# A change to a kernel

A Trainium2 kernel in raw Bass. Each change is traced through the code before it is run; then its result is given, and at the end why.

## The inputs

From the reference program:

~~~python
D_MODEL = 2048
BATCH = 1
SEQ = 512
DEPTH = 1
DEC_BATCH = 8
DEC_SEQ = 1
PAST_LEN = 512
PAGE_SIZE = 128
ATTN_HEADS = 8
ATTN_HEAD_DIM = 128
IDX_HEADS = 16
IDX_HEAD_DIM = 64
TOPK_MAX = 256
Q_BLOCK = 128
RET_HEADS = 8
RET_DK = 128
RET_DV = 128
RET_CHUNK = 128
ROPE_BASE = 10000.0
D_FF = 4 * D_MODEL
EPS = 1e-6
MIX_WIDTH = ATTN_HEADS * ATTN_HEAD_DIM + RET_HEADS * RET_DV
PROJ_SPLITS = (ATTN_HEADS * ATTN_HEAD_DIM, ATTN_HEAD_DIM, ATTN_HEAD_DIM,
               IDX_HEADS * IDX_HEAD_DIM, IDX_HEAD_DIM, IDX_HEADS,
               RET_HEADS * RET_DK, RET_HEADS * RET_DK, RET_HEADS * RET_DV, RET_HEADS * RET_DV)
PROJ_WIDTH = sum(PROJ_SPLITS)
kernel_name = 'dsa_retention_parallel_hybrid_step'
_drawn_inputs = setup_inputs
def setup_inputs(seed: int = 0) -> dict:
    key = jax.random.key(seed)
    ks = jax.random.split(key, 17)
    n_pages = PAST_LEN // PAGE_SIZE
    used = DEC_BATCH * n_pages
    n_pool = used + max(1, used // 4)
    f32 = jnp.float32
    gamma = 1.0 - jnp.exp2(-5.0 - jnp.arange(RET_HEADS, dtype=f32))
    ret_std = jnp.sqrt(1.0 / (1.0 - gamma ** 2)) * (RET_DK ** -0.5)
    page_table = jax.random.permutation(ks[6], n_pool)[:used].reshape(DEC_BATCH, n_pages).astype(jnp.int32)
    return {
        'x_prompt': jax.random.normal(ks[0], (BATCH, SEQ, D_MODEL), f32),
        'x_sample': jax.random.normal(ks[1], (DEC_BATCH, DEC_SEQ, D_MODEL), f32),
        'cache_k': jax.random.normal(ks[2], (n_pool, PAGE_SIZE, ATTN_HEAD_DIM), f32),
        'cache_v': jax.random.normal(ks[3], (n_pool, PAGE_SIZE, ATTN_HEAD_DIM), f32),
        'cache_idx_k': jax.random.normal(ks[4], (n_pool, PAGE_SIZE, IDX_HEAD_DIM), f32),
        'state_ret': jax.random.normal(ks[5], (DEC_BATCH, RET_HEADS, RET_DK, RET_DV), f32) * ret_std[None, :, None, None],
        'page_table': page_table,
        'norm1_g': 1.0 + 0.02 * jax.random.normal(ks[7], (D_MODEL,), f32),
        'w_in': jax.random.normal(ks[8], (D_MODEL, PROJ_WIDTH), f32) * (D_MODEL ** -0.5),
        'idx_k_norm_g': 1.0 + 0.02 * jax.random.normal(ks[9], (IDX_HEAD_DIM,), f32),
        'idx_k_norm_b': 0.02 * jax.random.normal(ks[10], (IDX_HEAD_DIM,), f32),
        'w_out': jax.random.normal(ks[11], (MIX_WIDTH, D_MODEL), f32) * (MIX_WIDTH ** -0.5),
        'norm2_g': 1.0 + 0.02 * jax.random.normal(ks[12], (D_MODEL,), f32),
        'w_up': jax.random.normal(ks[13], (D_MODEL, D_FF), f32) * (D_MODEL ** -0.5),
        'w_down': jax.random.normal(ks[14], (D_FF, D_MODEL), f32) * (D_FF ** -0.5),
        'final_norm_g': 1.0 + 0.02 * jax.random.normal(ks[15], (D_MODEL,), f32),
    }
def setup_inputs(seed=0):
    import zlib
    import numpy as np
    out = dict(_drawn_inputs(seed))
    spreads = {}
    factors = {'norm2_g': 3.364, 'final_norm_g': 2.733}
    for name, (base, spread) in spreads.items():
        noise = np.random.default_rng([zlib.crc32(name.encode()), seed]).standard_normal(out[name].shape)
        drawn = base * np.exp(spread * noise) if base else spread * noise
        out[name] = __import__('jax').numpy.asarray(drawn.astype(out[name].dtype))
    for name, factor in factors.items():
        out[name] = (out[name] * factor).astype(out[name].dtype)
    return out
~~~

## The kernel

This version passes the check below. Parts that the changes do not touch are left out, as marked.

~~~python
from contextlib import ExitStack, contextmanager
import concourse.bass as bass
from concourse import mybir
P = 128
D = 2048
KT = D // P
NP_, NS = 512, 8
T = NP_ + NS
HT = T // 2
QB = NP_ // P
NH = 8
IH, ID = 16, 64
TOPK = 128
PAGES = 4
CL = PAGES * P
CW = CL + 2
DFF = 4 * D
CH = 8
NCHUNK = DFF // (CH * P)
EPS = 1e-6
MASKED = -1e30
TAKEN = -3.0e38
OFF_QA, OFF_KA, OFF_VA, OFF_QI = 0, 1024, 1152, 1280
OFF_KI, OFF_QR, OFF_KR, OFF_VR, OFF_GR = 2304, 2384, 3408, 4432, 5456
KIWI = ID + IH
RING = 4
TILE_QI, TILE_QA, TILE_HEAD, TILE_OUT, TILE_MLP = 3, 11, 19, 51, 67
TAKEN0 = 2
UNITS = 2 * TILE_MLP + NCHUNK * (2 * CH + KT)
F32, F32R, BF16, I32 = mybir.dt.float32, mybir.dt.float32r, mybir.dt.bfloat16, mybir.dt.int32
ALU = mybir.AluOpType
ACT = mybir.ActivationFunctionType
X = mybir.AxisListType.X
def unit_of(tile):
    return 2 * tile
class Chain:
    def __init__(self, eng, sem):
        self.eng, self.sem, self.n, self.at = eng, sem, 0, 0
    def __call__(self, ins):
        ins.then_inc(self.sem, 1)
        self.n += 1
        self.eng.wait_ge(self.sem, self.at + self.n)
    @contextmanager
    def loop(self, count, per):
        at, n = self.at, self.n
        with self.eng.Fori(0, count) as i:
            self.at, self.n = at + i * per, n
            yield i
            assert self.n - n == per, f"{self.n - n} steps in a round, not {per}"
        self.at, self.n = at, n + count * per
def build(nc, x_prompt, x_sample, cache_k, cache_v, cache_idx_k, state_ret, page_table, norm1_g, w_in,
# ... lines 52 to 54 left out
    with ctx:
        BASE = 16512
        def at(name, offset, shape, dt=F32):
            return nc.alloc_sbuf_tensor_at(name, shape, dt, offset=BASE + offset)
        def sem(name):
            return ctx.enter_context(nc.semaphore(name))
        a_hi = at("a_hi", 0, [P, KT, T], F32R)
        a_lo = at("a_lo", 33280, [P, KT, T], F32R)
        w_raw = at("w_raw", 66560, [P, 2, 8, P])
        w_hi = at("w_hi", 74752, [P, RING, 8, P], F32R)
        w_lo = at("w_lo", 91136, [P, RING, 8, P], F32R)
        M0 = 107520
        mix = at("mix", M0, [P, KT, T])
# ... lines 68 to 73 left out
        xr = at("xr", R0, [P, KT, T])
# ... lines 75 to 85 left out
        rq = at("rq", R0, [P, T])
        rk = at("rk", R0 + 2080, [P, T])
        rv = at("rv", R0 + 4160, [P, T])
        rg = at("rg", R0 + 6240, [P, T])
        dh = at("dh", R0 + 8320, [P, NP_])
        ro = at("ro", R0 + 10368, [P, T])
        rs = at("rs", R0 + 12448, [P, NS, P])
# ... lines 93 to 101 left out
        const, ones, gcol, rb, kt, vtok, vs, kit, wi, am, st, pt_i = small.values()
# ... lines 103 to 124 left out
        sd_h = at("sd_h", H0, [P, 1280])
        pt_h = at("pt_h", H0 + 5120, [P, 1280])
        vbd = at("vbd", H0 + 5120, [NS, NS, P])
        ktok = at("ktok", H0 + 10240, [P, QB, P])
        rst = at("rst", H0 + 10240, [P, P])
        ks_tok = at("ks_tok", H0 + 12288, [NS, P])
        vtok_r = at("vtok_r", H0 + 12800, [P, QB, P])
        vs_tok = at("vs_tok", H0 + 14848, [NS, P])
        qc = at("qc", H0 + 15360, [P, NP_])
        t2 = at("t2", H0 + 17408, [P, T])
# ... lines 135 to 147 left out
        G = ctx.enter_context(nc.psum_tensor("product", [P, 4, 512], F32))
        B = ctx.enter_context(nc.psum_tensor("banks", [P, 4, 512], F32))
        def pair(p, rows=P):
            return G[0:rows, 2 * p:2 * p + 2, 0:HT]
        def halves(x):
            return x.rearrange("p (a b) -> p a b", a=2)
        def one(i):
            return bass.ds(i, 1)
        def row(x, i):
            return x[:, one(i), :].rearrange("p o n -> p (o n)")
        QOFF = [0, 128, 384, 768]
        KOFF = [0, 512, 896, 1152]
        xt_dram = nc.dram_tensor("x_transposed", (P, KT * T), F32).ap()
        s_raw = [sem(f"weights_loaded_{u}") for u in range(2)]
        s_hi, s_lo, s_used = sem("weights_hi"), sem("weights_lo"), sem("weights_used")
        s_evac = sem("tile_taken")
# ... lines 164 to 183 left out
                "head_exp", "head_p", "decay_loaded", "state_loaded", "prompt_state_stored",
                "sample_state_stored", "ret_v", "values_diagonal", "ret_squared", "gate_tanh",
                "ret_sqrt", "head_done"))
        (s_t1h, s_t1, s_xb, s_n2, s_n2m, s_n2v, s_n2s, s_rb2, s_t2h, s_t2, s_b, s_nf, s_nfm, s_nfv, s_nfs, s_yt,
         s_yx, s_ye, s_out, s_chain) = (
            sem(n) for n in (
                "mixed_hi", "mixed_lo", "x_back", "sum2", "sum2_spread", "var2", "sqrt2", "rms2_ready", "h2_hi",
                "h2_lo", "hidden_ready", "sumf", "sumf_spread", "varf", "sqrtf", "y_scaled", "y_turned",
                "y_taken", "y_stored", "vector_step"))
        block = ctx.enter_context(nc.Block())
        @block.sync
        def _(sp):
            def load_unit(slot, n, src, cols=P):
                if not isinstance(n, int) or n >= 2:
                    sp.wait_ge(s_lo, n - 1)
                sp.dma_start(w_raw[:, slot, :, 0:cols], src.rearrange("(k p) c -> p k c", p=P)).then_inc(s_raw[slot], 16)
            def rows(w, half, col, cols=P):
                return w[half * 1024:half * 1024 + 1024, bass.ds(col, cols)]
            sp.dma_start(pt_i[:, :], page_table.rearrange("b j -> (b j)")[None, :]).then_inc(s_pt, 16)
# ... lines 203 to 227 left out
                    load_unit(u % 2, unit_of(TILE_QA) + 4 * i + u, rows(w_in, u % 2, OFF_QA + 256 * i + P * (u // 2)))
            with sp.Fori(0, NH) as i:
                for u in range(8):
                    off = (OFF_QR, OFF_KR, OFF_VR, OFF_GR)[u // 2]
                    load_unit(u % 2, unit_of(TILE_HEAD) + 8 * i + u, rows(w_in, u % 2, off + P * i))
                    if u == 2:
                        sp.wait_ge(s_head, i + 1)
                        sp.dma_start(dh[:, :], decay[one(i), :, :].rearrange("a p n -> (a p) n")).then_inc(s_dh, 16)
                        sp.wait_ge(s_rso, 16 * i + 16)
                        sp.dma_start(rs[:, :, :], state_ret[:, one(i), :, :].rearrange("b a d e -> d (b a) e")
                                     ).then_inc(s_rs, 16)
                sp.wait_ge(s_xd, 24 * i + TAKEN0 + 19)
                sp.dma_start(rs_p[0, one(i), :, :].rearrange("a d e -> (a d) e"), rst[:, :]).then_inc(s_rst, 16)
                sp.wait_ge(s_xd, 24 * i + TAKEN0 + 21)
                sp.dma_start(rs_s[:, one(i), :, :].rearrange("b a d e -> d (b a) e"), rs[:, :, :]).then_inc(s_rso, 16)
            with sp.Fori(0, KT // 2) as i:
                for u in range(4):
                    load_unit(u % 2, unit_of(TILE_OUT) + 4 * i + u, rows(w_out, u % 2, 256 * i + P * (u // 2)))
# ... lines 246 to 254 left out
            sp.wait_ge(s_kvo, 64)
            sp.wait_ge(s_rst, 16 * NH + 16)
            sp.wait_ge(s_rso, 16 * NH + 16)
            sp.wait_ge(s_out, 16 * 5)
        @block.gpsimd
        def _(pool):
            def low(n, slot, raw, cols=P):
                pool.wait_ge(s_hi, n + 1)
                pool.wait_ge(s_raw[raw], 16 * (n // 2 + 1) if isinstance(n, int) else 0)
                nc.gpsimd.tensor_tensor(w_lo[:, slot, :, 0:cols], w_raw[:, raw, :, 0:cols],
                                        w_hi[:, slot, :, 0:cols].bitcast(F32), ALU.subtract).then_inc(s_lo, 1)
            for n in range(6):
                low(n, n % RING, n % 2, KIWI if n >= 4 else P)
            with pool.Fori(0, (UNITS - 6) // RING) as i:
                for u in range(RING):
                    n = 6 + 4 * i + u
                    slot, raw = (6 + u) % RING, u % 2
                    pool.wait_ge(s_hi, n + 1)
                    pool.wait_ge(s_raw[raw], 16 * (2 * i + 3 + u // 2 + 1))
                    nc.gpsimd.tensor_tensor(w_lo[:, slot, :, :], w_raw[:, raw, :, :],
                                            w_hi[:, slot, :, :].bitcast(F32), ALU.subtract).then_inc(s_lo, 1)
        @block.tensor
        def _(pe):
            def unit(n, slot, hi, lo, out, first, last, k0=0, cols=P, ready=None, ready_at=0):
                pe.wait_ge(s_lo, n + 1)
                for k in range(8):
                    if ready is not None:
                        pe.wait_ge(ready, ready_at + k0 + k + 1)
                    for part, (w, a) in enumerate(((w_hi, hi), (w_hi, lo), (w_lo, hi))):
                        for half in range(2):
                            last_mm = nc.tensor.matmul(
                                out[:, half, :], w[:, slot, k, 0:cols], a[:, k0 + k, half * HT:(half + 1) * HT],
                                start=(first and k == 0 and part == 0), stop=(last and k == 7 and part == 2))
                return last_mm
            def tile(m, m_static, n, base_unit, cols=P, ready=None, between=None):
                out = pair(m_static % 2)[0:cols]
                if m_static >= 2:
                    pe.wait_ge(s_evac, m - 1)
                a = unit(n, base_unit % RING, a_hi, a_lo, out, True, False, 0, cols, ready)
                a.then_inc(s_used, 1)
                if between:
                    between()
                b = unit(n + 1, (base_unit + 1) % RING, a_hi, a_lo, out, False, True, 8, cols, ready)
                b.then_inc(s_used, 1)
            def turn(out, x, n):
                return nc.tensor.transpose(out, x, ident[0:n, 0:n])
            def mm(out, lhsT, rhs, start=True, stop=True):
                return nc.tensor.matmul(out, lhsT, rhs, start=start, stop=stop, skip_group_check=True)
# ... lines 303 to 417 left out
            last.then_inc(s_so, 1)
            pe.wait_ge(s_head, 1)
            with pe.Fori(0, NH) as i:
                m0, n0 = TILE_HEAD + 4 * i, unit_of(TILE_HEAD) + 8 * i
                e0 = 24 * i
                def head_tile(u, between=None):
                    tile(m0 + u, TILE_HEAD + u, n0 + 2 * u, unit_of(TILE_HEAD) + 2 * u, between=between)
                def fill(e):
                    pe.wait_ge(s_xd, e0 + TAKEN0 + max(e - 3, 0))
                    return e % 4
                head_tile(0)
                pe.wait_ge(s_qc, i + 1)
                for b in range(QB):
                    x = fill(b)
                    mm(B[:, x, 0:P * (b + 1)], qc[:, b * P:(b + 1) * P], kt[:, 0:P * (b + 1)]).then_inc(s_xp, 1)
                head_tile(1)
                pe.wait_ge(s_pn, i + 1)
                for k in range(QB):
                    x = fill(4 + k)
                    for b in range(k, QB):
                        last = turn(B[:, x, (b - k) * P:(b - k + 1) * P],
                                    p_h[:, QOFF[b] + k * P:QOFF[b] + (k + 1) * P], P)
                    last.then_inc(s_xp, 1)
                pe.wait_ge(s_rk, i + 1)
                for k in range(QB):
                    x = fill(8 + k)
                    mm(B[:, x, 0:NP_ - k * P], rk[:, k * P:(k + 1) * P], rq[:, k * P:NP_]).then_inc(s_xp, 1)
                x = fill(12)
                for k in range(QB):
                    last = mm(B[:, x, k * P:NP_], vtok[:, k, :], pt_h[:, KOFF[k]:KOFF[k] + NP_ - k * P],
                              start=(k == 0), stop=(k == QB - 1))
                last.then_inc(s_xp, 1)
                x = fill(13)
                for k in range(QB):
                    last = turn(B[:, x, k * P:(k + 1) * P], rk[:, k * P:(k + 1) * P], P)
                last.then_inc(s_xp, 1)
                turn(B[0:NS, fill(14), 0:P], rk[:, NP_:T], P).then_inc(s_xp, 1)
                head_tile(2)
                pe.wait_ge(s_evac, m0 + 3)
                x = fill(15)
                for k in range(QB):
                    last = turn(B[:, x, k * P:(k + 1) * P], rv[:, k * P:(k + 1) * P], P)
                last.then_inc(s_xp, 1)
                turn(B[0:NS, fill(16), 0:P], rv[:, NP_:T], P).then_inc(s_xp, 1)
                x = fill(17)
                pe.wait_ge(s_xd, e0 + TAKEN0 + 16)
                for k in range(QB):
                    last = mm(B[:, x, k * P:NP_], vtok_r[:, k, :], sd_h[:, KOFF[k]:KOFF[k] + NP_ - k * P],
                              start=(k == 0), stop=(k == QB - 1))
                last.then_inc(s_xp, 1)
                x = fill(18)
                for k in range(QB):
                    last = mm(B[:, x, 0:P], ktok[:, k, :], vtok_r[:, k, :], start=(k == 0), stop=(k == QB - 1))
                last.then_inc(s_xp, 1)
                pe.wait_ge(s_vbd, i + 1)
                for j in range(2):
                    x = fill(19 + j)
                    mm(B[:, x, :], ks_tok[:, :], vbd[:, 4 * j:4 * j + 4, :]).then_inc(s_xp, 1)
                def sample_output():
                    x = fill(21)
                    pe.wait_ge(s_xd, e0 + TAKEN0 + 21)
                    for b in range(NS):
                        last = mm(B[:, x, b:b + 1], rs[:, b, :], rq[:, NP_ + b:NP_ + b + 1])
                    last.then_inc(s_xp, 1)
                head_tile(3, between=sample_output)
                pe.wait_ge(s_sq, 2 * i + 2)
                for half in range(2):
                    mm(B[:, fill(22 + half), 0:HT], ones[:, :], rv[:, half * HT:(half + 1) * HT]).then_inc(s_xp, 1)
            with pe.Fori(0, KT // 2) as i:
                for u in range(2):
                    tile(TILE_OUT + 2 * i + u, TILE_OUT + u, unit_of(TILE_OUT) + 4 * i + 2 * u,
                         unit_of(TILE_OUT) + 2 * u, ready=s_t1)
            pe.wait_ge(s_n2, KT + 1)
            for half in range(2):
                last = mm(B[:, half, 0:HT], ones[:, :], ssum[:, half * HT:(half + 1) * HT])
            last.then_inc(s_n2m, 1)
            with pe.Fori(0, NCHUNK) as c:
                m0, n0 = TILE_MLP + 24 * c, unit_of(TILE_MLP) + 32 * c
# ... lines 496 to 521 left out
        def _(act):
            def high(n, slot, raw, cols=P, first=False):
                act.wait_ge(s_raw[raw], 16 * (n // 2 + 1) if isinstance(n, int) else n)
                if not first:
                    act.wait_ge(s_used, n - 3)
                nc.scalar.copy(w_hi[:, slot, :, 0:cols], w_raw[:, raw, :, 0:cols]).then_inc(s_hi, 1)
            def high_at(base, four_i, u):
                act.wait_ge(s_raw[u % 2], 8 * four_i + 16 * ((base + u) // 2 + 1))
                act.wait_ge(s_used, four_i + base + u - 3)
                nc.scalar.copy(w_hi[:, (base + u) % RING, :, :], w_raw[:, u % 2, :, :]).then_inc(s_hi, 1)
            def act_fn(out, in_, fn, **kw):
                return nc.scalar.activation(out, in_, fn, **kw)
# ... lines 534 to 598 left out
            for b in range(NS):
# ... lines 600 to 602 left out
                nc.scalar.copy(kt_b[:, b % 2, 0:CL], B[:, b % 2, :])
                nc.scalar.copy(kt_b[:, b % 2, CL:CL + 1], kt[:, NP_ + b:NP_ + b + 1]).then_inc(s_ak, 1)
            act.wait_ge(s_nms, 1)
            act_fn(p_s[:, :], p_s[:, :], ACT.Exp, bias=st[0:64, 42:43], accum_out=st[0:64, 43:44]).then_inc(s_exps, 1)
            with act.Fori(0, NH) as i:
                base, i8 = unit_of(TILE_HEAD) + 2, 8 * i
                def swap(m, done):
                    act.wait_ge(s_used, 2 * m + 2)
                    p = m_pair
                    nc.scalar.copy(t2[0:64, :].rearrange("p (a b) -> p a b", a=2), G[64:128, 2 * p:2 * p + 2, 0:HT])
                    nc.scalar.copy(t2[64:128, :].rearrange("p (a b) -> p a b", a=2), G[0:64, 2 * p:2 * p + 2, 0:HT]
                                   ).then_inc(s_swap, 1)
                high_at(base, i8, 0)
                high_at(base, i8, 1)
                act.wait_ge(s_head, i + 1)
                m_pair = TILE_HEAD % 2
                swap(TILE_HEAD + 4 * i, 0)
                for b in range(QB):
                    act.wait_ge(s_nm, 4 * i + b + 1)
                    n = slice(QOFF[b], QOFF[b] + P * (b + 1))
                    act_fn(p_h[:, n], p_h[:, n], ACT.Exp, bias=st[:, 25 + b:26 + b],
                           accum_out=st[:, 29 + b:30 + b]).then_inc(s_exp, 1)
                high_at(base, i8, 2)
                high_at(base, i8, 3)
                act.wait_ge(s_rq, i + 1)
                m_pair = (TILE_HEAD + 1) % 2
                swap(TILE_HEAD + 1 + 4 * i, 1)
                high_at(base, i8, 4)
                high_at(base, i8, 5)
                act.wait_ge(s_xd, 24 * i + TAKEN0 + 18)
                act_fn(rv[:, 0:NP_], ro[:, 0:NP_], ACT.Square).then_inc(s_sq, 1)
                high_at(base, i8, 6)
                high_at(base, i8, 7)
                act.wait_ge(s_xd, 24 * i + TAKEN0 + 22)
                act_fn(rv[:, NP_:T], ro[:, NP_:T], ACT.Square).then_inc(s_sq, 1)
                act.wait_ge(s_evac, TILE_HEAD + 4 * i + 4)
                act_fn(t2[:, :], rg[:, :], ACT.Tanh, scale=0.5).then_inc(s_th, 1)
                act.wait_ge(s_xd, 24 * i + TAKEN0 + 24)
                act_fn(rk[:, :], rv[:, :], ACT.Sqrt).then_inc(s_hs, 1)
            act.wait_ge(s_head, NH + 1)
            act.dma_start(xr[:, :, :].rearrange("p k t -> p (k t)"), xt_dram).then_inc(s_xb, 16)
            act.wait_ge(s_used, unit_of(TILE_OUT))
            for k in range(KT):
                nc.scalar.copy(a_hi[:, k, :], mix[:, k, :]).then_inc(s_t1h, 1)
            with act.Fori(0, KT // 2) as i:
                for u in range(4):
                    high_at(unit_of(TILE_OUT) + 2, 4 * i, u)
            act.wait_ge(s_evac, TILE_MLP)
            for k in range(KT):
                act_fn(a_hi[:, k, :], xr[:, k, :], ACT.Identity, scale=g2[:, k:k + 1]).then_inc(s_t2h, 1)
            act.wait_ge(s_n2v, 1)
            act_fn(ny[:, :], nv[:, :], ACT.Sqrt).then_inc(s_n2s, 1)
            first = unit_of(TILE_MLP) + 2
            with act.Fori(0, (UNITS - first) // 4) as i:
                for u in range(4):
                    high_at(first, 4 * i, u)
            for u in range((UNITS - first) % 4):
                high_at(first, (UNITS - first) // 4 * 4, u)
            act.wait_ge(s_nfv, 1)
            act_fn(ny[:, :], nv[:, :], ACT.Sqrt).then_inc(s_nfs, 1)
            for q in range(4):
                act.wait_ge(s_yx, 4 * q + 4)
# ... lines 665 to 672 left out
        def _(dve):
            v = nc.vector
            step = Chain(dve, s_chain)
            def newton(y, var, t):
                step(v.reciprocal(y, y))
                step(v.tensor_tensor(t, var, y, ALU.mult))
                step(v.tensor_tensor(t, t, y, ALU.mult))
                step(v.tensor_scalar(t, t, -0.5, 1.5, ALU.mult, ALU.add))
                step(v.tensor_tensor(y, y, t, ALU.mult))
# ... lines 682 to 706 left out
            def scaled(out, m, p, rows_=P):
                dve.wait_ge(s_used, 2 * m + 2)
                v.tensor_tensor(out, pair(p, rows_), halves(rb[0:rows_, :]), ALU.mult).then_inc(s_evac, 1)
# ... lines 710 to 729 left out
            def spread(x):
                return x.unsqueeze(2).to_broadcast([P, 5, ID])
            def per_column(x):
                return x.unsqueeze(1).to_broadcast([P, 5, ID])
# ... lines 734 to 803 left out
                def take(scores, n_rows):
                    for _ in range(TOPK // 8 // 4):
                        m8 = st[0:n_rows, 48:56]
                        step(v.max(m8, scores))
                        v.tensor_copy(st[:, 65:66], st[:, 64:65])
                        step(v.match_replace(scores, m8, scores, TAKEN))
                        v.tensor_copy(st[:, 65:66], st[:, 64:65])
# ... lines 811 to 839 left out
            with step.loop(NH, 12) as i:
                m0, e0 = TILE_HEAD + 4 * i, 24 * i
                def full(e):
                    dve.wait_ge(s_xp, e0 + e + 1)
                    return e % 4
                def rotate(out, m, p, s_out, nth, c):
                    dve.wait_ge(s_used, 2 * m + 2)
                    dve.wait_ge(s_swap, 2 * i + nth)
                    v.scalar_tensor_tensor(out=halves(out), in0=pair(p), scalar=c, in1=halves(cs[:, 0, :]),
                                           op0=ALU.mult, op1=ALU.mult)
                    v.scalar_tensor_tensor(out=t2[:, :], in0=t2[:, :], scalar=c, in1=cs[:, 1, :],
                                           op0=ALU.mult, op1=ALU.mult).then_inc(s_evac, 1)
                    dve.wait_ge(s_evac, m + 1)
                    v.tensor_tensor(out, out, t2[:, :], ALU.add).then_inc(s_out, 1)
                v.tensor_copy(st[:, 37:41], zeta[:, :, one(i)].rearrange("p k o -> p (k o)"))
                step(v.tensor_copy(st[:, 41:42], gamma[:, one(i)]))
                v.tensor_copy(qc[:, :], row(qa, i)[:, 0:NP_]).then_inc(s_qc, 1)
                rotate(rq[:, :], m0, TILE_HEAD % 2, s_rq, 1, 1.0)
                for b in range(QB):
                    n = slice(QOFF[b], QOFF[b] + P * (b + 1))
                    x = full(b)
                    v.scalar_tensor_tensor(out=p_h[:, n], in0=B[:, x, 0:P * (b + 1)], scalar=scale,
                                           in1=cmask if b == 0 else am[:, b - 1, 0:P * (b + 1)],
                                           op0=ALU.mult, op1=ALU.add).then_inc(s_xd, 1)
                    dve.wait_ge(s_xd, e0 + TAKEN0 + b + 1)
                    v.tensor_reduce(st[:, 25 + b:26 + b], p_h[:, n], X, ALU.max, negate=True).then_inc(s_nm, 1)
                for b in range(QB):
                    n = slice(QOFF[b], QOFF[b] + P * (b + 1))
                    dve.wait_ge(s_exp, 4 * i + b + 1)
                    step(v.reciprocal(st[:, 33 + b:34 + b], st[:, 29 + b:30 + b]))
                    last = v.tensor_scalar(p_h[:, n], p_h[:, n], st[:, 33 + b:34 + b], None, ALU.mult)
                last.then_inc(s_pn, 1)
                rotate(rk[:, :], m0 + 1, (TILE_HEAD + 1) % 2, s_rk, 2, P ** -0.5)
                for k in range(QB):
                    n = NP_ - k * P
                    v.tensor_copy(pt_h[:, KOFF[k]:KOFF[k] + n], B[:, full(4 + k), 0:n]).then_inc(s_xd, 1)
                dve.wait_ge(s_dh, 16 * i + 16)
                for k in range(QB):
                    n = NP_ - k * P
                    v.tensor_tensor(sd_h[:, KOFF[k]:KOFF[k] + n], B[:, full(8 + k), 0:n], dh[:, 0:n], ALU.mult
                                    ).then_inc(s_xd, 1)
                v.tensor_copy(row(mix, i)[:, 0:NP_], B[:, full(12), :]).then_inc(s_xd, 1)
                dve.wait_ge(s_rst, 16 * i + 16)
                v.tensor_tensor(ktok[:, :, :], B[:, full(13), :].rearrange("p (k d) -> p k d", d=P),
                                st[:, 37:41].unsqueeze(2).to_broadcast([P, QB, P]), ALU.mult).then_inc(s_xd, 1)
                v.tensor_copy(ks_tok[:, :], B[0:NS, full(14), 0:P]).then_inc(s_xd, 1)
                scaled(halves(rv[:, :]), m0 + 2, TILE_HEAD % 2)
                v.tensor_copy(vtok_r[:, :, :], B[:, full(15), :].rearrange("p (k d) -> p k d", d=P)).then_inc(s_xd, 1)
                v.tensor_copy(vs_tok[:, :], B[0:NS, full(16), 0:P]).then_inc(s_xd, 1)
                dve.wait_ge(s_xd, e0 + TAKEN0 + 17)
                v.tensor_tensor(vbd[:, :, :], vs_tok[:, :].unsqueeze(1).to_broadcast([NS, NS, P]),
                                ident[0:NS, 0:NS].unsqueeze(2).to_broadcast([NS, NS, P]), ALU.mult).then_inc(s_vbd, 1)
                v.tensor_copy(ro[:, 0:NP_], B[:, full(17), :]).then_inc(s_xd, 1)
                v.tensor_copy(rst[:, :], B[:, full(18), 0:P]).then_inc(s_xd, 1)
                dve.wait_ge(s_rs, 16 * i + 16)
                for j in range(2):
                    r4 = rs[:, 4 * j:4 * j + 4, :]
                    v.scalar_tensor_tensor(out=r4, in0=r4, scalar=st[:, 41:42],
                                           in1=B[:, full(19 + j), :].rearrange("p (b e) -> p b e", e=P),
                                           op0=ALU.mult, op1=ALU.add).then_inc(s_xd, 1)
                v.tensor_copy(ro[:, NP_:T], B[:, full(21), 0:NS]).then_inc(s_xd, 1)
                dve.wait_ge(s_used, 2 * (m0 + 3) + 2)
                v.tensor_tensor(halves(rg[:, :]), pair((TILE_HEAD + 1) % 2), halves(rb[:, :]), ALU.mult
                                ).then_inc(s_evac, 1)
                dve.wait_ge(s_evac, m0 + 4)
                for half in range(2):
                    v.tensor_scalar(rv[:, half * HT:(half + 1) * HT], B[:, full(22 + half), 0:HT], 1.0 / P, EPS,
                                    ALU.mult, ALU.add).then_inc(s_xd, 1)
                dve.wait_ge(s_th, i + 1)
                step(v.scalar_tensor_tensor(out=rg[:, :], in0=t2[:, :], scalar=1.0, in1=rg[:, :],
                                            op0=ALU.add, op1=ALU.mult))
                dve.wait_ge(s_hs, i + 1)
                newton(rk[:, :], rv[:, :], rq[:, :])
                step(v.tensor_tensor(rk[:, :], rk[:, :], ro[:, :], ALU.mult))
                v.scalar_tensor_tensor(out=row(mix, i + NH), in0=rk[:, :], scalar=0.5, in1=rg[:, :],
                                       op0=ALU.mult, op1=ALU.mult).then_inc(s_head, 1)
            for k in range(KT):
                dve.wait_ge(s_t1h, k + 1)
                v.tensor_tensor(a_lo[:, k, :], mix[:, k, :], a_hi[:, k, :].bitcast(F32), ALU.subtract
                                ).then_inc(s_t1, 1)
            v.memset(ssum[:, :], 0.0).then_inc(s_n2, 1)
            dve.wait_ge(s_xb, 16)
            with step.loop(KT // 2, 2) as i:
                for u in range(2):
                    t = 2 * i + u
                    m = TILE_OUT + t
                    dve.wait_ge(s_used, 2 * m + 2)
                    xt = row(xr, t)
                    v.tensor_tensor(halves(xt), pair((TILE_OUT + u) % 2), halves(xt), ALU.add).then_inc(s_evac, 1)
# ... lines 929 to 932 left out
            def inverse_rms(s_m, s_v, s_s, between=None):
                dve.wait_ge(s_m, 1)
                v.tensor_scalar(halves(nv[:, :]), B[:, 0:2, 0:HT], 1.0 / D, EPS, ALU.mult, ALU.add).then_inc(s_v, 1)
                if between:
                    between()
                dve.wait_ge(s_s, 1)
                newton(ny[:, :], nv[:, :], u1[:, :])
                step(v.tensor_copy(rb[:, :], ny[:, :]))
            def split_h2():
                for k in range(KT):
                    dve.wait_ge(s_t2h, k + 1)
                    v.scalar_tensor_tensor(out=a_lo[:, k, :], in0=xr[:, k, :], scalar=g2[:, k:k + 1],
                                           in1=a_hi[:, k, :].bitcast(F32), op0=ALU.mult, op1=ALU.subtract
                                           ).then_inc(s_t2, 1)
# ... lines 947 to 982 left out
_INS = ['x_prompt', 'x_sample', 'cache_k', 'cache_v', 'cache_idx_k', 'state_ret', 'page_table', 'norm1_g', 'w_in',
        'idx_k_norm_g', 'idx_k_norm_b', 'w_out', 'norm2_g', 'w_up', 'w_down', 'final_norm_g']
_OUTS = [(1, 512, 2048), (8, 1, 2048), (1, 512, 128), (1, 512, 128), (1, 512, 64), (1, 8, 128, 128),
# ... lines 986 to 1006 left out
def kernel(**inputs):
# ... lines 1008 to 1017 left out
    for name, a in arrays.items():
        args.append(nc.dram_tensor(name, a.shape, _mybir.dt.from_np(a.dtype), kind="ExternalInput").ap())
    for i, shape in enumerate(_OUTS):
        args.append(nc.dram_tensor(f"out_{i}_dram", shape, _mybir.dt.float32, kind="ExternalOutput").ap())
# ... lines 1022 to 1025 left out
~~~

## The check

Each version is built for the chip and then run in the instruction-level simulator with its race detector on. The run must end, and the outputs must be finite and agree with the reference within bounds. A version can fail by a data race, a semaphore race, a deadlock, NaN or inf, wrong values, a read of memory that it has not written, or a refusal by the build. The simulator fills memory that was never written with NaN and refuses most reads of bytes that still belong to an earlier tile.

## Change 1, to the kernel above

~~~diff
--- before.py
+++ after.py
@@ -184,10 +184,10 @@
                 "head_exp", "head_p", "decay_loaded", "state_loaded", "prompt_state_stored",
                 "sample_state_stored", "ret_v", "values_diagonal", "ret_squared", "gate_tanh",
                 "ret_sqrt", "head_done"))
-        (s_t1h, s_t1, s_xb, s_n2, s_n2m, s_n2v, s_n2s, s_rb2, s_t2h, s_t2, s_b, s_nf, s_nfm, s_nfv, s_nfs, s_yt,
+        (s_t1h, s_t1p, s_t1, s_xb, s_n2, s_n2m, s_n2v, s_n2s, s_rb2, s_t2h, s_t2, s_b, s_nf, s_nfm, s_nfv, s_nfs, s_yt,
          s_yx, s_ye, s_out, s_chain) = (
             sem(n) for n in (
-                "mixed_hi", "mixed_lo", "x_back", "sum2", "sum2_spread", "var2", "sqrt2", "rms2_ready", "h2_hi",
+                "mixed_hi", "mixed_lo_pool", "mixed_lo", "x_back", "sum2", "sum2_spread", "var2", "sqrt2", "rms2_ready", "h2_hi",
                 "h2_lo", "hidden_ready", "sumf", "sumf_spread", "varf", "sqrtf", "y_scaled", "y_turned",
                 "y_taken", "y_stored", "vector_step"))
         block = ctx.enter_context(nc.Block())
@@ -228,7 +228,7 @@
                     load_unit(u % 2, unit_of(TILE_QA) + 4 * i + u, rows(w_in, u % 2, OFF_QA + 256 * i + P * (u // 2)))
             with sp.Fori(0, NH) as i:
                 for u in range(8):
-                    off = (OFF_QR, OFF_KR, OFF_VR, OFF_GR)[u // 2]
+                    off = (OFF_VR, OFF_QR, OFF_KR, OFF_GR)[u // 2]
                     load_unit(u % 2, unit_of(TILE_HEAD) + 8 * i + u, rows(w_in, u % 2, off + P * i))
                     if u == 2:
                         sp.wait_ge(s_head, i + 1)
@@ -236,9 +236,8 @@
                         sp.wait_ge(s_rso, 16 * i + 16)
                         sp.dma_start(rs[:, :, :], state_ret[:, one(i), :, :].rearrange("b a d e -> d (b a) e")
                                      ).then_inc(s_rs, 16)
-                sp.wait_ge(s_xd, 24 * i + TAKEN0 + 19)
+                sp.wait_ge(s_xd, 24 * i + TAKEN0 + 21)
                 sp.dma_start(rs_p[0, one(i), :, :].rearrange("a d e -> (a d) e"), rst[:, :]).then_inc(s_rst, 16)
-                sp.wait_ge(s_xd, 24 * i + TAKEN0 + 21)
                 sp.dma_start(rs_s[:, one(i), :, :].rearrange("b a d e -> d (b a) e"), rs[:, :, :]).then_inc(s_rso, 16)
             with sp.Fori(0, KT // 2) as i:
                 for u in range(4):
@@ -265,21 +264,30 @@
                                         w_hi[:, slot, :, 0:cols].bitcast(F32), ALU.subtract).then_inc(s_lo, 1)
             for n in range(6):
                 low(n, n % RING, n % 2, KIWI if n >= 4 else P)
-            with pool.Fori(0, (UNITS - 6) // RING) as i:
-                for u in range(RING):
-                    n = 6 + 4 * i + u
-                    slot, raw = (6 + u) % RING, u % 2
-                    pool.wait_ge(s_hi, n + 1)
-                    pool.wait_ge(s_raw[raw], 16 * (2 * i + 3 + u // 2 + 1))
-                    nc.gpsimd.tensor_tensor(w_lo[:, slot, :, :], w_raw[:, raw, :, :],
-                                            w_hi[:, slot, :, :].bitcast(F32), ALU.subtract).then_inc(s_lo, 1)
+            def low_units(first, last):
+                with pool.Fori(0, (last - first) // RING) as i:
+                    for u in range(RING):
+                        slot, raw = (first + u) % RING, u % 2
+                        pool.wait_ge(s_hi, first + 4 * i + u + 1)
+                        pool.wait_ge(s_raw[raw], 16 * (2 * i + (first + u) // 2 + 1))
+                        nc.gpsimd.tensor_tensor(w_lo[:, slot, :, :], w_raw[:, raw, :, :],
+                                                w_hi[:, slot, :, :].bitcast(F32), ALU.subtract).then_inc(s_lo, 1)
+            low_units(6, unit_of(TILE_OUT) + 4)
+            for k in range(NH):
+                pool.wait_ge(s_t1h, k + 1)
+                nc.gpsimd.tensor_tensor(a_lo[:, k, :], mix[:, k, :], a_hi[:, k, :].bitcast(F32), ALU.subtract
+                                        ).then_inc(s_t1p, 1)
+            low_units(unit_of(TILE_OUT) + 4, UNITS)
         @block.tensor
         def _(pe):
             def unit(n, slot, hi, lo, out, first, last, k0=0, cols=P, ready=None, ready_at=0):
                 pe.wait_ge(s_lo, n + 1)
                 for k in range(8):
                     if ready is not None:
-                        pe.wait_ge(ready, ready_at + k0 + k + 1)
+                        if ready is s_t1:
+                            pe.wait_ge(*((s_t1p, k0 + k + 1) if k0 + k < NH else (s_t1, k0 + k + 1 - NH)))
+                        else:
+                            pe.wait_ge(ready, ready_at + k0 + k + 1)
                     for part, (w, a) in enumerate(((w_hi, hi), (w_hi, lo), (w_lo, hi))):
                         for half in range(2):
                             last_mm = nc.tensor.matmul(
@@ -425,64 +433,66 @@
                 def fill(e):
                     pe.wait_ge(s_xd, e0 + TAKEN0 + max(e - 3, 0))
                     return e % 4
+                def values_and_scores():
+                    pe.wait_ge(s_evac, m0 + 1)
+                    x = fill(0)
+                    for k in range(QB):
+                        last = turn(B[:, x, k * P:(k + 1) * P], rv[:, k * P:(k + 1) * P], P)
+                    last.then_inc(s_xp, 1)
+                    turn(B[0:NS, fill(1), 0:P], rv[:, NP_:T], P).then_inc(s_xp, 1)
+                    pe.wait_ge(s_qc, i + 1)
+                    for b in range(QB):
+                        mm(B[:, fill(2 + b), 0:P * (b + 1)], qc[:, b * P:(b + 1) * P], kt[:, 0:P * (b + 1)]
+                           ).then_inc(s_xp, 1)
+                def output_and_decay():
+                    x = fill(10)
+                    pe.wait_ge(s_xd, e0 + TAKEN0 + 10)
+                    for k in range(QB):
+                        last = mm(B[:, x, k * P:NP_], vtok[:, k, :], pt_h[:, KOFF[k]:KOFF[k] + NP_ - k * P],
+                                  start=(k == 0), stop=(k == QB - 1))
+                    last.then_inc(s_xp, 1)
+                    pe.wait_ge(s_rk, i + 1)
+                    for k in range(QB):
+                        mm(B[:, fill(11 + k), 0:NP_ - k * P], rk[:, k * P:(k + 1) * P], rq[:, k * P:NP_]
+                           ).then_inc(s_xp, 1)
+                    x = fill(15)
+                    for k in range(QB):
+                        last = turn(B[:, x, k * P:(k + 1) * P], rk[:, k * P:(k + 1) * P], P)
+                    last.then_inc(s_xp, 1)
+                    turn(B[0:NS, fill(16), 0:P], rk[:, NP_:T], P).then_inc(s_xp, 1)
                 head_tile(0)
-                pe.wait_ge(s_qc, i + 1)
-                for b in range(QB):
-                    x = fill(b)
-                    mm(B[:, x, 0:P * (b + 1)], qc[:, b * P:(b + 1) * P], kt[:, 0:P * (b + 1)]).then_inc(s_xp, 1)
-                head_tile(1)
+                head_tile(1, between=values_and_scores)
+                head_tile(2)
                 pe.wait_ge(s_pn, i + 1)
                 for k in range(QB):
-                    x = fill(4 + k)
+                    x = fill(6 + k)
                     for b in range(k, QB):
                         last = turn(B[:, x, (b - k) * P:(b - k + 1) * P],
                                     p_h[:, QOFF[b] + k * P:QOFF[b] + (k + 1) * P], P)
                     last.then_inc(s_xp, 1)
-                pe.wait_ge(s_rk, i + 1)
-                for k in range(QB):
-                    x = fill(8 + k)
-                    mm(B[:, x, 0:NP_ - k * P], rk[:, k * P:(k + 1) * P], rq[:, k * P:NP_]).then_inc(s_xp, 1)
-                x = fill(12)
-                for k in range(QB):
-                    last = mm(B[:, x, k * P:NP_], vtok[:, k, :], pt_h[:, KOFF[k]:KOFF[k] + NP_ - k * P],
-                              start=(k == 0), stop=(k == QB - 1))
-                last.then_inc(s_xp, 1)
-                x = fill(13)
-                for k in range(QB):
-                    last = turn(B[:, x, k * P:(k + 1) * P], rk[:, k * P:(k + 1) * P], P)
-                last.then_inc(s_xp, 1)
-                turn(B[0:NS, fill(14), 0:P], rk[:, NP_:T], P).then_inc(s_xp, 1)
-                head_tile(2)
-                pe.wait_ge(s_evac, m0 + 3)
-                x = fill(15)
-                for k in range(QB):
-                    last = turn(B[:, x, k * P:(k + 1) * P], rv[:, k * P:(k + 1) * P], P)
-                last.then_inc(s_xp, 1)
-                turn(B[0:NS, fill(16), 0:P], rv[:, NP_:T], P).then_inc(s_xp, 1)
-                x = fill(17)
-                pe.wait_ge(s_xd, e0 + TAKEN0 + 16)
+                head_tile(3, between=output_and_decay)
+                pe.wait_ge(s_vbd, i + 1)
+                for j in range(2):
+                    x = fill(17 + j)
+                    pe.wait_ge(s_xd, e0 + TAKEN0 + 17)
+                    mm(B[:, x, :], ks_tok[:, :], vbd[:, 4 * j:4 * j + 4, :]).then_inc(s_xp, 1)
+                x = fill(19)
                 for k in range(QB):
                     last = mm(B[:, x, k * P:NP_], vtok_r[:, k, :], sd_h[:, KOFF[k]:KOFF[k] + NP_ - k * P],
                               start=(k == 0), stop=(k == QB - 1))
                 last.then_inc(s_xp, 1)
-                x = fill(18)
+                x = fill(20)
                 for k in range(QB):
                     last = mm(B[:, x, 0:P], ktok[:, k, :], vtok_r[:, k, :], start=(k == 0), stop=(k == QB - 1))
                 last.then_inc(s_xp, 1)
-                pe.wait_ge(s_vbd, i + 1)
-                for j in range(2):
-                    x = fill(19 + j)
-                    mm(B[:, x, :], ks_tok[:, :], vbd[:, 4 * j:4 * j + 4, :]).then_inc(s_xp, 1)
-                def sample_output():
-                    x = fill(21)
-                    pe.wait_ge(s_xd, e0 + TAKEN0 + 21)
-                    for b in range(NS):
-                        last = mm(B[:, x, b:b + 1], rs[:, b, :], rq[:, NP_ + b:NP_ + b + 1])
-                    last.then_inc(s_xp, 1)
-                head_tile(3, between=sample_output)
-                pe.wait_ge(s_sq, 2 * i + 2)
-                for half in range(2):
-                    mm(B[:, fill(22 + half), 0:HT], ones[:, :], rv[:, half * HT:(half + 1) * HT]).then_inc(s_xp, 1)
+                x = fill(21)
+                pe.wait_ge(s_xd, e0 + TAKEN0 + 19)
+                for b in range(NS):
+                    last = mm(B[:, x, b:b + 1], rs[:, b, :], rq[:, NP_ + b:NP_ + b + 1])
+                last.then_inc(s_xp, 1)
+                for n, cols in enumerate((slice(0, NP_), slice(NP_, T))):
+                    pe.wait_ge(s_sq, 2 * i + 1 + n)
+                    mm(B[:, fill(22 + n), 0:cols.stop - cols.start], ones[:, :], rv[:, cols]).then_inc(s_xp, 1)
             with pe.Fori(0, KT // 2) as i:
                 for u in range(2):
                     tile(TILE_OUT + 2 * i + u, TILE_OUT + u, unit_of(TILE_OUT) + 4 * i + 2 * u,
@@ -604,8 +614,10 @@
                 nc.scalar.copy(kt_b[:, b % 2, CL:CL + 1], kt[:, NP_ + b:NP_ + b + 1]).then_inc(s_ak, 1)
             act.wait_ge(s_nms, 1)
             act_fn(p_s[:, :], p_s[:, :], ACT.Exp, bias=st[0:64, 42:43], accum_out=st[0:64, 43:44]).then_inc(s_exps, 1)
+            for u in range(2):
+                high_at(unit_of(TILE_HEAD) + 2, 0, u)
             with act.Fori(0, NH) as i:
-                base, i8 = unit_of(TILE_HEAD) + 2, 8 * i
+                base, i8 = unit_of(TILE_HEAD) + 4, 8 * i
                 def swap(m, done):
                     act.wait_ge(s_used, 2 * m + 2)
                     p = m_pair
@@ -614,9 +626,6 @@
                                    ).then_inc(s_swap, 1)
                 high_at(base, i8, 0)
                 high_at(base, i8, 1)
-                act.wait_ge(s_head, i + 1)
-                m_pair = TILE_HEAD % 2
-                swap(TILE_HEAD + 4 * i, 0)
                 for b in range(QB):
                     act.wait_ge(s_nm, 4 * i + b + 1)
                     n = slice(QOFF[b], QOFF[b] + P * (b + 1))
@@ -624,40 +633,41 @@
                            accum_out=st[:, 29 + b:30 + b]).then_inc(s_exp, 1)
                 high_at(base, i8, 2)
                 high_at(base, i8, 3)
-                act.wait_ge(s_rq, i + 1)
                 m_pair = (TILE_HEAD + 1) % 2
-                swap(TILE_HEAD + 1 + 4 * i, 1)
+                swap(TILE_HEAD + 1 + 4 * i, 0)
                 high_at(base, i8, 4)
                 high_at(base, i8, 5)
-                act.wait_ge(s_xd, 24 * i + TAKEN0 + 18)
-                act_fn(rv[:, 0:NP_], ro[:, 0:NP_], ACT.Square).then_inc(s_sq, 1)
+                act.wait_ge(s_rq, i + 1)
+                m_pair = (TILE_HEAD + 2) % 2
+                swap(TILE_HEAD + 2 + 4 * i, 1)
                 high_at(base, i8, 6)
                 high_at(base, i8, 7)
+                act.wait_ge(s_evac, TILE_HEAD + 4 * i + 4)
+                act_fn(t2[:, :], rg[:, :], ACT.Tanh, scale=0.5).then_inc(s_th, 1)
+                act.wait_ge(s_xd, 24 * i + TAKEN0 + 20)
+                act_fn(rv[:, 0:NP_], ro[:, 0:NP_], ACT.Square).then_inc(s_sq, 1)
                 act.wait_ge(s_xd, 24 * i + TAKEN0 + 22)
                 act_fn(rv[:, NP_:T], ro[:, NP_:T], ACT.Square).then_inc(s_sq, 1)
-                act.wait_ge(s_evac, TILE_HEAD + 4 * i + 4)
-                act_fn(t2[:, :], rg[:, :], ACT.Tanh, scale=0.5).then_inc(s_th, 1)
                 act.wait_ge(s_xd, 24 * i + TAKEN0 + 24)
                 act_fn(rk[:, :], rv[:, :], ACT.Sqrt).then_inc(s_hs, 1)
-            act.wait_ge(s_head, NH + 1)
-            act.dma_start(xr[:, :, :].rearrange("p k t -> p (k t)"), xt_dram).then_inc(s_xb, 16)
             act.wait_ge(s_used, unit_of(TILE_OUT))
             for k in range(KT):
+                if k == KT - 1:
+                    act.wait_ge(s_head, NH + 1)
                 nc.scalar.copy(a_hi[:, k, :], mix[:, k, :]).then_inc(s_t1h, 1)
+            act.dma_start(xr[:, :, :].rearrange("p k t -> p (k t)"), xt_dram).then_inc(s_xb, 16)
             with act.Fori(0, KT // 2) as i:
                 for u in range(4):
-                    high_at(unit_of(TILE_OUT) + 2, 4 * i, u)
+                    high_at(unit_of(TILE_OUT) + 4, 4 * i, u)
             act.wait_ge(s_evac, TILE_MLP)
             for k in range(KT):
                 act_fn(a_hi[:, k, :], xr[:, k, :], ACT.Identity, scale=g2[:, k:k + 1]).then_inc(s_t2h, 1)
             act.wait_ge(s_n2v, 1)
             act_fn(ny[:, :], nv[:, :], ACT.Sqrt).then_inc(s_n2s, 1)
-            first = unit_of(TILE_MLP) + 2
+            first = unit_of(TILE_MLP) + 4
             with act.Fori(0, (UNITS - first) // 4) as i:
                 for u in range(4):
                     high_at(first, 4 * i, u)
-            for u in range((UNITS - first) % 4):
-                high_at(first, (UNITS - first) // 4 * 4, u)
             act.wait_ge(s_nfv, 1)
             act_fn(ny[:, :], nv[:, :], ACT.Sqrt).then_inc(s_nfs, 1)
             for q in range(4):
@@ -854,14 +864,16 @@
                 v.tensor_copy(st[:, 37:41], zeta[:, :, one(i)].rearrange("p k o -> p (k o)"))
                 step(v.tensor_copy(st[:, 41:42], gamma[:, one(i)]))
                 v.tensor_copy(qc[:, :], row(qa, i)[:, 0:NP_]).then_inc(s_qc, 1)
-                rotate(rq[:, :], m0, TILE_HEAD % 2, s_rq, 1, 1.0)
+                scaled(halves(rv[:, :]), m0, TILE_HEAD % 2)
+                v.tensor_copy(vtok_r[:, :, :], B[:, full(0), :].rearrange("p (k d) -> p k d", d=P)).then_inc(s_xd, 1)
+                v.tensor_copy(vs_tok[:, :], B[0:NS, full(1), 0:P]).then_inc(s_xd, 1)
                 for b in range(QB):
                     n = slice(QOFF[b], QOFF[b] + P * (b + 1))
-                    x = full(b)
+                    x = full(2 + b)
                     v.scalar_tensor_tensor(out=p_h[:, n], in0=B[:, x, 0:P * (b + 1)], scalar=scale,
                                            in1=cmask if b == 0 else am[:, b - 1, 0:P * (b + 1)],
                                            op0=ALU.mult, op1=ALU.add).then_inc(s_xd, 1)
-                    dve.wait_ge(s_xd, e0 + TAKEN0 + b + 1)
+                    dve.wait_ge(s_xd, e0 + TAKEN0 + b + 3)
                     v.tensor_reduce(st[:, 25 + b:26 + b], p_h[:, n], X, ALU.max, negate=True).then_inc(s_nm, 1)
                 for b in range(QB):
                     n = slice(QOFF[b], QOFF[b] + P * (b + 1))
@@ -869,41 +881,35 @@
                     step(v.reciprocal(st[:, 33 + b:34 + b], st[:, 29 + b:30 + b]))
                     last = v.tensor_scalar(p_h[:, n], p_h[:, n], st[:, 33 + b:34 + b], None, ALU.mult)
                 last.then_inc(s_pn, 1)
-                rotate(rk[:, :], m0 + 1, (TILE_HEAD + 1) % 2, s_rk, 2, P ** -0.5)
+                rotate(rq[:, :], m0 + 1, (TILE_HEAD + 1) % 2, s_rq, 1, 1.0)
                 for k in range(QB):
                     n = NP_ - k * P
-                    v.tensor_copy(pt_h[:, KOFF[k]:KOFF[k] + n], B[:, full(4 + k), 0:n]).then_inc(s_xd, 1)
+                    v.tensor_copy(pt_h[:, KOFF[k]:KOFF[k] + n], B[:, full(6 + k), 0:n]).then_inc(s_xd, 1)
+                rotate(rk[:, :], m0 + 2, TILE_HEAD % 2, s_rk, 2, P ** -0.5)
+                v.tensor_copy(row(mix, i)[:, 0:NP_], B[:, full(10), :]).then_inc(s_xd, 1)
                 dve.wait_ge(s_dh, 16 * i + 16)
                 for k in range(QB):
                     n = NP_ - k * P
-                    v.tensor_tensor(sd_h[:, KOFF[k]:KOFF[k] + n], B[:, full(8 + k), 0:n], dh[:, 0:n], ALU.mult
+                    v.tensor_tensor(sd_h[:, KOFF[k]:KOFF[k] + n], B[:, full(11 + k), 0:n], dh[:, 0:n], ALU.mult
                                     ).then_inc(s_xd, 1)
-                v.tensor_copy(row(mix, i)[:, 0:NP_], B[:, full(12), :]).then_inc(s_xd, 1)
                 dve.wait_ge(s_rst, 16 * i + 16)
-                v.tensor_tensor(ktok[:, :, :], B[:, full(13), :].rearrange("p (k d) -> p k d", d=P),
+                v.tensor_tensor(ktok[:, :, :], B[:, full(15), :].rearrange("p (k d) -> p k d", d=P),
                                 st[:, 37:41].unsqueeze(2).to_broadcast([P, QB, P]), ALU.mult).then_inc(s_xd, 1)
-                v.tensor_copy(ks_tok[:, :], B[0:NS, full(14), 0:P]).then_inc(s_xd, 1)
-                scaled(halves(rv[:, :]), m0 + 2, TILE_HEAD % 2)
-                v.tensor_copy(vtok_r[:, :, :], B[:, full(15), :].rearrange("p (k d) -> p k d", d=P)).then_inc(s_xd, 1)
-                v.tensor_copy(vs_tok[:, :], B[0:NS, full(16), 0:P]).then_inc(s_xd, 1)
-                dve.wait_ge(s_xd, e0 + TAKEN0 + 17)
+                v.tensor_copy(ks_tok[:, :], B[0:NS, full(16), 0:P]).then_inc(s_xd, 1)
                 v.tensor_tensor(vbd[:, :, :], vs_tok[:, :].unsqueeze(1).to_broadcast([NS, NS, P]),
                                 ident[0:NS, 0:NS].unsqueeze(2).to_broadcast([NS, NS, P]), ALU.mult).then_inc(s_vbd, 1)
-                v.tensor_copy(ro[:, 0:NP_], B[:, full(17), :]).then_inc(s_xd, 1)
-                v.tensor_copy(rst[:, :], B[:, full(18), 0:P]).then_inc(s_xd, 1)
+                scaled(halves(rg[:, :]), m0 + 3, (TILE_HEAD + 1) % 2)
                 dve.wait_ge(s_rs, 16 * i + 16)
                 for j in range(2):
                     r4 = rs[:, 4 * j:4 * j + 4, :]
                     v.scalar_tensor_tensor(out=r4, in0=r4, scalar=st[:, 41:42],
-                                           in1=B[:, full(19 + j), :].rearrange("p (b e) -> p b e", e=P),
+                                           in1=B[:, full(17 + j), :].rearrange("p (b e) -> p b e", e=P),
                                            op0=ALU.mult, op1=ALU.add).then_inc(s_xd, 1)
+                v.tensor_copy(ro[:, 0:NP_], B[:, full(19), :]).then_inc(s_xd, 1)
+                v.tensor_copy(rst[:, :], B[:, full(20), 0:P]).then_inc(s_xd, 1)
                 v.tensor_copy(ro[:, NP_:T], B[:, full(21), 0:NS]).then_inc(s_xd, 1)
-                dve.wait_ge(s_used, 2 * (m0 + 3) + 2)
-                v.tensor_tensor(halves(rg[:, :]), pair((TILE_HEAD + 1) % 2), halves(rb[:, :]), ALU.mult
-                                ).then_inc(s_evac, 1)
-                dve.wait_ge(s_evac, m0 + 4)
-                for half in range(2):
-                    v.tensor_scalar(rv[:, half * HT:(half + 1) * HT], B[:, full(22 + half), 0:HT], 1.0 / P, EPS,
+                for n, cols in enumerate((slice(0, NP_), slice(NP_, T))):
+                    v.tensor_scalar(rv[:, cols], B[:, full(22 + n), 0:cols.stop - cols.start], 1.0 / P, EPS,
                                     ALU.mult, ALU.add).then_inc(s_xd, 1)
                 dve.wait_ge(s_th, i + 1)
                 step(v.scalar_tensor_tensor(out=rg[:, :], in0=t2[:, :], scalar=1.0, in1=rg[:, :],
@@ -913,7 +919,7 @@
                 step(v.tensor_tensor(rk[:, :], rk[:, :], ro[:, :], ALU.mult))
                 v.scalar_tensor_tensor(out=row(mix, i + NH), in0=rk[:, :], scalar=0.5, in1=rg[:, :],
                                        op0=ALU.mult, op1=ALU.mult).then_inc(s_head, 1)
-            for k in range(KT):
+            for k in range(NH, KT):
                 dve.wait_ge(s_t1h, k + 1)
                 v.tensor_tensor(a_lo[:, k, :], mix[:, k, :], a_hi[:, k, :].bitcast(F32), ALU.subtract
                                 ).then_inc(s_t1, 1)
~~~

### Trace

1. Hunks in order.
 - Semaphores: `s_t1p` ("mixed_lo_pool") is added; names and tuple grow alike.
 - Sync queue: the weight order in a head becomes V, Q, K, G. The wait before the `rst` store becomes `TAKEN0 + 21`, and the second wait goes.
 - GpSimd: the low-part loop becomes `low_units`, split at `unit_of(TILE_OUT) + 4`. Between the halves, `a_lo` rows 0..7 are made from `mix` and `a_hi`.
 - Tensor: `unit` waits on `s_t1p` or `s_t1`. The 24 events per head are renumbered, with fills of B banks 0..3 placed inside tiles 1 and 3.
 - Scalar: two `high_at` calls go ahead of the head loop and `base` rises by 2. Swaps, squares and tanh move; the `s_head` wait in the head goes. The x-back DMA moves, and later bases rise by 2.
 - Vector: V is evacuated first, then Q, K, G, with events renumbered. `a_lo` rows 8..15 only.

2. Tile and pair numbers. `TILE_HEAD` = 19, so head 0 has tiles 19..22 in G pairs 1, 0, 1, 0. `rotate(rq[:, :], m0 + 1, (TILE_HEAD + 1) % 2, ...)` reads pair 0 and `rotate(rk[:, :], m0 + 2, TILE_HEAD % 2, ...)` reads pair 1. Scalar's `m_pair` values are 20 % 2 = 0 and 21 % 2 = 1. They agree.

3. Does `t2` lose its guard with the removed `act.wait_ge(s_head, i + 1)`? The first swap now follows four Exps that wait `s_nm` up to 4i + 4. Vector raises those in head i, after the previous head's `step(...)` that read `t2` had completed. For `swap(..., 1)`, `act.wait_ge(s_rq, i + 1)` follows the add that read `t2`. No overlap arises there.

4. Is `vs_tok` safe for `vbd` without its wait of 17? It is event 1 now, and `dve.wait_ge(s_xd, e0 + TAKEN0 + b + 3)` with b = 0 asks for 5 counts at e0 = 0, which includes that copy. `vbd` covers bytes H0+5120 to 9216, over `pt_h`. The Tensor read of `pt_h` is event 10 and Vector has passed `full(16)` by then. Ordered.

5. `rv` in the new order: written by `scaled` (m0), and Tensor waits `s_evac, m0 + 1` before turning it. The Square waits `TAKEN0 + 20`, which is event 19, past events 0 and 1. Event 22 is 512 fp32 columns, exactly one 2 KiB bank, and event 23 is 8 columns. Both follow `s_sq` 2i + 1 and 2i + 2.

6. `fill` inside tile 1 at i = 0: `fill(5)` needs `s_xd` >= 2 + 2 = 4, that is events 0 and 1, which Vector takes straight after `scaled`. No cycle there. In tile 3, event 10 waits 12, which is events 6..9, and event 11 waits `s_rk` >= 1.

7. Weight units, Scalar side. `unit_of(TILE_HEAD)` = 38, so head 0 consumes units 38..45: tile 0 is 38, 39; tile 1 is 40, 41; tile 2 is 42, 43; tile 3 is 44, 45. The two added calls before the loop make 40 and 41. With `base` = 42, calls u = 0, 1 make 42, 43; u = 2, 3 make 44, 45; u = 4, 5 make 46, 47; u = 6, 7 make 48, 49. So u = 4 and later belong to head 1.

8. Ring slots: unit 46 needs `s_used` >= 43 and reuses slot 2 after unit 42; unit 47 needs 44, after unit 43. Tile 2 precedes the `s_pn` wait on Tensor, so both arrive. The ring permits running this far ahead.

9. Are the raw bytes of unit 46 loaded when Scalar asks for them? `act.wait_ge(s_raw[u % 2], 8 * four_i + 16 * ((base + u) // 2 + 1))` at i = 0, u = 4 asks `s_raw[0]` >= 16 * (46 // 2 + 1) = 384. The Sync queue raises `s_raw[0]` by 16 per even unit; after head 0's eight loads (38..45), evens 0..44 give 23 * 16 = 368. The next load is unit 46, at u = 0 of the following round of `with sp.Fori(0, NH) as i:`.

10. What stands between load 45 and load 46 on the Sync queue? At the end of round 0: `sp.wait_ge(s_xd, 24 * i + TAKEN0 + 21)`, asking `s_xd` >= 23. That is events 0..20 of head 0 taken by Vector, the last being the copy into `rst`.

11. Can Vector reach event 20 before Scalar passes u = 4? Vector's order after `s_pn` is: rotate `rq`, events 6..9, rotate `rk`, event 10, and on. Rotate `rk` holds `dve.wait_ge(s_swap, 2 * i + nth)` with nth = 2, so `s_swap` >= 2. On Scalar the order is `high_at(base, i8, 2)`, `high_at(base, i8, 3)`, the swap of tile 20 (`s_swap` = 1), `high_at(base, i8, 4)`, `high_at(base, i8, 5)`, the wait for `s_rq`, and only then the swap of tile 21 (`s_swap` = 2).

12. The stop values. Vector takes events 0..9, so `s_xd` = 2 + 10 = 12, and halts at `s_swap` >= 2. Tensor issues event 10 inside tile 3 and halts at `s_rk` >= 1. Scalar halts at `s_raw[0]` >= 384 with 368. The Sync queue halts at `s_xd` >= 23 with 12. GpSimd has no high part of unit 46 to subtract. Scalar needs Sync, Sync needs Vector, Vector needs Scalar: a closed cycle.

13. Does anything else break it? Only `load_unit` raises `s_raw` and only Vector takes head events. `TAKEN0` = 2 is already counted. The version before had u = 4, 5 make units 44, 45, loaded in round 0, and asked for unit 46 only after `s_xd` 18 + 2; its remaining way to event 20 needed nothing further from Scalar, so that cycle was open. The lead of two more units, together with the second swap now coming behind u = 4, 5, closes it.

14. A second place of the same kind: unit 49 (u = 7) is loaded after `sp.wait_ge(s_head, i + 1)` in round 1, asking `s_head` >= 2, the end of head 0. Scalar asks for unit 49 ahead of the Tanh, and Vector needs `s_th` before that last `s_head` increment. Moving only the store waits would still leave this cycle.

15. After the loop: Scalar copies `mix` rows 0..14 into `a_hi`, with `s_head` >= NH + 1 waited only before row 15. Row k + 8 is written at the end of head k, and Scalar's last Sqrt waits on head 7's events, so rows 8..14 are complete. GpSimd's `a_lo` operands are all SBUF, so the bar on PSUM does not touch them. `(UNITS - first) % 4` with UNITS = 134 + 8 * 32 = 390 and first = 138 is 252 % 4 = 0, so the dropped tail is empty. `low_units` covers 6..106 (100 units) and 106..390 (284), both divisible by 4.

16. Weighing: buffer reuse, counts and PSUM widths close. The cycle of steps 9 to 12 depends on no timing and occurs in head 0, before the post-loop code runs. The forecast is that the run stops there with Scalar, Vector, Tensor and Sync waiting.

Verdict before the run: it deadlocks (chance of passing: 3 in 100).

### Result

The version deadlocked.

~~~text
DeadlockException: Deadlock detected!
simulate(): machine quiescent with 7 timeline(s) still parked — deadlock:
  Core 0: SP waits for DVE, DVE waits for ACT, ACT waits for SP.
  The program has branches, so an instruction said to be still to come may never run.
  Core 0: SP is stuck at I-597 (DMACopy, kernel.py:240): head_bank_taken (Sem167) is 12 and must be >= 23. DVE I-4868 (TensorCopy, kernel.py:868) adds 1 on each pass of its loop, and DVE is stuck in that loop at I-4971; 23 more instructions would add to it.
  Core 0: DVE is stuck at I-4971 (TensorScalarPtr, kernel.py:858): halves_swapped (Sem163) is 1 and must be >= 2. ACT I-3988 (TensorCopy, kernel.py:625) adds 1 on each pass of its loop, and ACT is stuck in that loop at I-3993; 1 more instruction would add to it.
  Core 0: ACT is stuck at I-3993 (RegisterAlu, just before kernel.py:541): weights_loaded_0 (Sem100) is 368 and must be >= 384. SP I-517 (DMACopy, kernel.py:199) adds 16 on each pass of its loop, and SP is stuck in that loop at I-597; 9 more instructions would add to it.
  Core 0: PL is stuck at I-5555 (FusedRegOps, just before kernel.py:273): weights_hi (Sem102) is 46 and must be >= 47. ACT I-3944 (TensorCopy, kernel.py:541) adds 1 on each pass of its loop, and ACT is stuck in that loop at I-3993; 15 more instructions would add to it.
  Core 0: PE is stuck at I-2506 (RegisterAlu, just before kernel.py:310): ret_k (Sem165) is 0 and must be >= 1. DVE I-4976 (TensorTensor, kernel.py:863) would add 1, but comes 3 instructions after I-4971, where DVE is stuck.
~~~

## Trying a fix

Steps 9 to 12 found the ring: `weights_loaded_0` 368 of 384, `head_bank_taken` 12 of 23, `halves_swapped` 1 of 2. Units 46 and 47 must follow the second swap. Step 14's unit 49 must follow the Sqrt, since its load awaits `s_head`.

~~~diff
--- before.py
+++ after.py
@@ -636,11 +636,10 @@
                 m_pair = (TILE_HEAD + 1) % 2
                 swap(TILE_HEAD + 1 + 4 * i, 0)
-                high_at(base, i8, 4)
-                high_at(base, i8, 5)
                 act.wait_ge(s_rq, i + 1)
                 m_pair = (TILE_HEAD + 2) % 2
                 swap(TILE_HEAD + 2 + 4 * i, 1)
+                high_at(base, i8, 4)
+                high_at(base, i8, 5)
                 high_at(base, i8, 6)
-                high_at(base, i8, 7)
                 act.wait_ge(s_evac, TILE_HEAD + 4 * i + 4)
                 act_fn(t2[:, :], rg[:, :], ACT.Tanh, scale=0.5).then_inc(s_th, 1)
@@ -651,4 +650,5 @@
                 act.wait_ge(s_xd, 24 * i + TAKEN0 + 24)
                 act_fn(rk[:, :], rv[:, :], ACT.Sqrt).then_inc(s_hs, 1)
+                high_at(base, i8, 7)
             act.wait_ge(s_used, unit_of(TILE_OUT))
             for k in range(KT):
~~~

After the second swap, Vector reaches event 20 with nothing further from Scalar, so the loads of units 46 to 48 follow. Unit 49 is asked for once `s_hs` lets the head end. Unit order and ring counts stay the same. The remaining risk lies after the loop: GpSimd may still read `mix` rows 0 to 7 while Vector clears `ssum`, whose address is not printed. A pass is likelier than not. Chance of passing: 77 in 100.

The patched version passed the check.

The patched version passes, so with both moves the cycle is gone; it was not run on a chip. The patch cures the fault. It gives up making units 46 and 47 ahead of the second swap and unit 49 ahead of the Tanh. "must follow" is too strong: the waits on the Sync queue could be moved instead. No run tested the `high_at(base, i8, 7)` move alone. The forecast's worry over `ssum` rested on left-out lines, and no race was reported.

## Why change 1 failed

The deciding rule is in the code: each queue meets its waits in program order, so a weight load sits behind every wait written ahead of it on the Sync queue. In the kernel before, `base` was `unit_of(TILE_HEAD) + 2`. Unit 46 was u = 6, after both swaps, and Vector needed nothing more from Scalar to reach event 20. A chip would hang too (not run): the Trainium skill's page on hangs lists unsatisfiable semaphore waits as a cause.

The trace in hindsight. Steps 9 to 12 decided it, and the message bears them out. Step 8 holds as well: the message finds Tensor at `ret_k` inside tile 3, past tile 2, so units 42 and 43 were used. The ring did not stop Scalar, which stopped at `s_raw`, ahead of the `s_used` wait for unit 46. Step 14's second cycle was not reached by that run. The patched version does not have it, because Scalar asks for unit 49 only after the Sqrt. The closures in steps 3 to 6 for work after the stop, and step 15, are not shown by the failing run; the patched version ran through those lines and passed.

To carry over. When a change makes one engine prepare weights further ahead, find the units that cross into the next loop round. For each of them, list every wait on the loading queue before its load, and check that none depends on what the preparing engine does after it asks for that unit.
